# A change to a kernel

A Trainium2 kernel in Tile for eight cores. Each change is traced through the code before it is run; then its result is given, and at the end why.

## The inputs

From the reference program:

~~~python
D_MODEL = 2048
BATCH = 1
SEQ = 256
DEPTH = 2
N_MIXERS = 2
N_A_LAYERS = (DEPTH + 1) // 2
N_B_LAYERS = DEPTH // 2
SWA_HEADS = 32
SWA_KV_HEADS = 4
SWA_HEAD_DIM = D_MODEL // SWA_HEADS
SWA_GROUP = SWA_HEADS // SWA_KV_HEADS
SWA_WINDOW = 128
SWA_BLOCK = SWA_WINDOW
SWA_QKV_COLS = (SWA_HEADS + 2 * SWA_KV_HEADS) * SWA_HEAD_DIM
DIFF_HEADS = 16
DIFF_HEAD_DIM = D_MODEL // (2 * DIFF_HEADS)
DIFF_V_DIM = 2 * DIFF_HEAD_DIM
Q_BLOCK = 128
MEM_LEN = 256
X_HEADS = 4
X_HEAD_DIM = 128
X_WIDTH = X_HEADS * X_HEAD_DIM
D_FF = 5632
CONV_WIDTH = 3
RMS_EPS = 1e-6
NEG_INF = -1e30
kernel_name = "hybrid_swa_sink_diffattn_memxattn_convffn"
_drawn_inputs = setup_float32
def setup_float32(seed: int = 0) -> dict:
    key = jax.random.key(0)
    ks = iter(jax.random.split(key, 32))
    f32 = jnp.float32
    def normal(shape, scale):
        return jax.random.normal(next(ks), shape, f32) * scale
    def gain(shape):
        return 1.0 + normal(shape, 0.02)
    out_scale = (2.0 * DEPTH) ** -0.5
    return {
        "x": normal((BATCH, SEQ, D_MODEL), 1.0),
        "mem": normal((BATCH, MEM_LEN, D_MODEL), 1.0),
        "norm_mix": gain((DEPTH, D_MODEL)),
        "norm_cross": gain((DEPTH, D_MODEL)),
        "norm_mem": gain((DEPTH, D_MODEL)),
        "norm_ffn": gain((DEPTH, D_MODEL)),
        "norm_final": gain((D_MODEL,)),
        "swa_w_qkv": normal((N_A_LAYERS, D_MODEL, SWA_QKV_COLS), D_MODEL ** -0.5),
        "swa_w_o": normal((N_A_LAYERS, SWA_HEADS * SWA_HEAD_DIM, D_MODEL), (SWA_HEADS * SWA_HEAD_DIM) ** -0.5 * out_scale),
        "swa_sinks": normal((N_A_LAYERS, SWA_HEADS), 0.5),
        "diff_w_qkv": normal((N_B_LAYERS, D_MODEL, 3 * D_MODEL), D_MODEL ** -0.5),
        "diff_w_o": normal((N_B_LAYERS, DIFF_HEADS * DIFF_V_DIM, D_MODEL), (DIFF_HEADS * DIFF_V_DIM) ** -0.5 * out_scale),
        "diff_lambda_q1": normal((N_B_LAYERS, DIFF_HEAD_DIM), 0.1),
        "diff_lambda_k1": normal((N_B_LAYERS, DIFF_HEAD_DIM), 0.1),
        "diff_lambda_q2": normal((N_B_LAYERS, DIFF_HEAD_DIM), 0.1),
        "diff_lambda_k2": normal((N_B_LAYERS, DIFF_HEAD_DIM), 0.1),
        "diff_subln": gain((N_B_LAYERS, DIFF_V_DIM)),
        "x_w_q": normal((DEPTH, D_MODEL, X_WIDTH), D_MODEL ** -0.5),
        "x_w_kv": normal((DEPTH, D_MODEL, 2 * X_WIDTH), D_MODEL ** -0.5),
        "x_w_o": normal((DEPTH, X_WIDTH, D_MODEL), X_WIDTH ** -0.5 * out_scale),
        "ffn_w_up": normal((DEPTH, D_MODEL, 2 * D_FF), D_MODEL ** -0.5),
        "ffn_conv_w": normal((DEPTH, CONV_WIDTH, 2 * D_FF), CONV_WIDTH ** -0.5),
        "ffn_conv_b": normal((DEPTH, 2 * D_FF), 0.02),
        "ffn_w_down": normal((DEPTH, D_FF, D_MODEL), D_FF ** -0.5 * out_scale),
    }
def setup_float32(seed=0):
    import zlib
    import numpy as np
    out = dict(_drawn_inputs(seed))
    spreads = {}
    factors = {'norm_mix': 4.917,
     'norm_cross': 8.0,
     'norm_mem': 8.0,
     'norm_ffn': 4.617,
     'norm_final': 2.787,
     'swa_sinks': 3.119,
     'diff_lambda_q2': 8.0,
     'diff_subln': 8.0,
     'ffn_conv_b': 4.715}
    for name, (base, spread) in spreads.items():
        noise = np.random.default_rng([zlib.crc32(name.encode()), seed]).standard_normal(out[name].shape)
        drawn = base * np.exp(spread * noise) if base else spread * noise
        out[name] = __import__('jax').numpy.asarray(drawn.astype(out[name].dtype))
    for name, factor in factors.items():
        out[name] = (out[name] * factor).astype(out[name].dtype)
    return out
def setup_inputs():
    return {k: jnp.asarray(v).astype(jnp.bfloat16) for k, v in setup_float32(0).items()}
~~~

## The kernel

This version passes the check below. Parts that the changes do not touch are left out, as marked.

~~~python
import math
import numpy as np
import concourse.bass as bass
from concourse import mybir
BF = mybir.dt.bfloat16
F32 = mybir.dt.float32
F16 = mybir.dt.float16
ALU = mybir.AluOpType
ACT = mybir.ActivationFunctionType
# ... lines 10 to 15 stand in the diff
LAMBDA_INIT = 0.8 - 0.6 * math.exp(-0.3 * 1)
def input_shard_spec():
    return {
        "swa_w_o": (None, ALL, None),
        "swa_sinks": (None, ALL),
        "diff_w_o": (None, ALL, None),
        "ffn_w_down": (None, ALL, None),
    }
def _distance_tables():
    i = np.arange(128)[:, None].astype(np.float32)
    j = np.arange(128)[None, :].astype(np.float32)
    masked = np.float32(1e30)
    cur = np.where(i >= j, i - j, masked)
    swa_prev = np.where(j > i, i - j + 128, masked)
    full_prev = i - j + 128
    return np.concatenate([swa_prev, cur, full_prev], axis=1).astype(np.float32)
def _slope_table():
    t = np.zeros((8, 8), np.float32)
    for r in range(8):
        for k in range(4):
            t[r, k] = -(2.0 ** (-8.0 * (4 * r + k + 1) / 32))
        for k in range(2):
            t[r, 4 + k] = -(2.0 ** (-8.0 * (2 * r + k + 1) / 16))
    return t
def kernel(tc, ins, outs):
    nc = tc.nc
    from contextlib import ExitStack
    with ExitStack() as es:
        _body(tc, nc, ins, outs[0], es)
def _body(tc, nc, ins, out, es):
    V, S, T, G = nc.vector, nc.scalar, nc.tensor, nc.gpsimd
    const = es.enter_context(tc.sbuf_pool(name="const", bufs=1))
    wp = es.enter_context(tc.sbuf_pool(name="wp", bufs=1))
    wk = es.enter_context(tc.sbuf_pool(name="wk", bufs=2))
# ... lines 50 to 70 stand in the diff
        nc.sync.dma_start(out=t[:], in_=src.rearrange("(a p) n -> p a n", p=128))
        return t
    def w4(src):
        shape = [128, src.shape[0] // 128, src.shape[1]]
        t = wp.tile(shape, BF, name="w4", tag="w4", bufs=WB4)
        nc.sync.dma_start(out=t[:], in_=src.rearrange("(a p) n -> p a n", p=128))
        return t
    dist_d = nc.inline_tensor(_distance_tables(), name="dist_tab")
    slope_d = nc.inline_tensor(_slope_table(), name="slope_tab")
    ident_d = nc.inline_tensor(np.eye(128, dtype=np.float32), name="ident_tab")
    identf = ctile([128, 128], F32, "identf")
    S.dma_start(out=identf[:], in_=ident_d[:, :])
    g_nat = ctile([128, 128], BF, "g_nat")
    for n, key in enumerate(("norm_mix", "norm_cross", "norm_mem", "norm_ffn")):
        S.dma_start(out=g_nat[32 * n:32 * n + 32, :], in_=ins[key][:, :].rearrange("l (a p) -> (l a) p", p=128))
    gf_nat = ctile([16, 128], BF, "gf_nat")
    S.dma_start(out=gf_nat[:], in_=ins["norm_final"][:].rearrange("(a p) -> a p", p=128))
    ident = ctile([128, 128], BF, "ident")
    V.tensor_copy(ident[:], identf[:])
    ones_d = ctile([128, 128], F32, "ones_d")
    V.memset(ones_d[:], 1.0 / 2048)
    ones_v = ctile([128, 128], BF, "ones_v")
    V.memset(ones_v[:], 1.0 / 128)
# ... lines 94 to 100 stand in the diff
    G_MIX, G_CROSS, G_MEM, G_FFN, G_FIN = 0, 2, 4, 6, 8
    wq_src = ins["swa_w_qkv"][0]
    w_q0 = w8(wq_src[:, bass.ds(pid * 256, 256)])
    w_kv0 = wp.tile([128, 16, 128], BF, name="w4", tag="w4", bufs=WB4)
    hp = pid // 2
    nc.sync.dma_start(out=w_kv0[:, :, 0:64], in_=wq_src[:, bass.ds(hp * 64 + 2048, 64)].rearrange("(a p) n -> p a n", p=128))
    nc.sync.dma_start(out=w_kv0[:, :, 64:128], in_=wq_src[:, bass.ds(hp * 64 + 2304, 64)].rearrange("(a p) n -> p a n", p=128))
    dist = ctile([128, 384], F32, "dist")
    S.dma_start(out=dist[:], in_=dist_d[:, :])
    slope = ctile([128, 8], F32, "slope")
    G.dma_start(out=slope[:], in_=slope_d[bass.ds(pidg, 1), :].partition_broadcast(128) if False else slope_d[bass.ds(pidg, 1), :].broadcast_to([128, 8]))
    sinkb16 = ctile([128, 4], BF, "sinkb16")
    G.dma_start(out=sinkb16[:], in_=ins["swa_sinks"][:, :].broadcast_to([128, 4]))
    sinkb = ctile([128, 4], F32, "sinkb")
    V.tensor_copy(sinkb[:], sinkb16[:])
    bm0 = ctile([128, 4, 256], F32, "bm0")
    for k in range(4):
        V.tensor_scalar(bm0[:, k, :], dist[:, 0:256], slope[:, k:k + 1], None, ALU.mult)
    bm1 = ctile([128, 2, 256], F32, "bm1")
    lq = ctile([128, 4, 64], BF, "lq")
    for n, key in enumerate(("diff_lambda_q1", "diff_lambda_k1", "diff_lambda_q2", "diff_lambda_k2")):
        G.dma_start(out=lq[:, n, :], in_=ins[key][:, :].broadcast_to([128, 64]))
    gsub16 = ctile([128, 1], BF, "gsub16")
    G.dma_start(out=gsub16[:], in_=ins["diff_subln"][0, :].rearrange("(p o) -> p o", o=1))
    gsub = ctile([128, 1], F32, "gsub")
    lamv = ctile([128, 4], F32, "lamv")
    cw_nat = ctile([88, 128], BF, "cw_nat")
    for l in range(2):
        b0 = 44 * l
        for kind in range(2):
            base = pidg * 704 + 5632 * kind
            G.dma_start(
                out=cw_nat[b0 + 15 * kind:b0 + 15 * kind + 15, :],
                in_=ins["ffn_conv_w"][l, :, bass.ds(base, 640)].rearrange("k (c p) -> k c p", p=128),
            )
            G.dma_start(
                out=cw_nat[b0 + 30:b0 + 33, 64 * kind:64 * kind + 64],
                in_=ins["ffn_conv_w"][l, :, bass.ds(base + 640, 64)],
            )
            G.dma_start(
                out=cw_nat[b0 + 33 + 5 * kind:b0 + 38 + 5 * kind, :],
                in_=ins["ffn_conv_b"][l, bass.ds(base, 640)].rearrange("(c p) -> c p", p=128),
            )
            G.dma_start(
                out=cw_nat[b0 + 43:b0 + 44, 64 * kind:64 * kind + 64],
                in_=ins["ffn_conv_b"][l:l + 1, bass.ds(base + 640, 64)],
            )
    cw = ctile([128, 88], F32, "cw")
    ag_q = [ctile([128, 8, 256], F16, f"ag_q{X}") for X in range(2)]
    ag_f = ag_q
    a2a_o = [ctile([128, 8, 512], F16, f"a2a_o{X}") for X in range(2)]
    a2a_f = [t[:].rearrange("p r f -> p (r f)")[:, 0:2048].rearrange("p (r f) -> p r f", r=8) for t in a2a_o]
    kvall = [ctile([128, 8, 192], F32, "kvall0"), ctile([128, 8, 256], F16, "kvall1")]
    kall = [kvall[0][:, :, 0:128], kvall[1][:, :, 0:128]]
    vall = [kvall[0][:].bitcast(F16)[:, :, 256:384], kvall[1][:, :, 128:256]]
    evout = [t[:].rearrange("p r f -> p (r f)").bitcast(BF) for t in ag_q]
# ... lines 157 to 164 stand in the diff
    def gather(dst, src, pattern="R p f -> S p R f"):
        sem = cc.sems[used[0]]
        used[0] += 1
        inc = cc.remote_dma_broadcast_einops(dst, src[:], remote_sem=sem, repeat=pattern)
        cc.wait_inc(sem, inc, acquire=[dst])
    def alltoall(dst, src):
        dst = dst[:]
        sem = cc.sems[used[0]]
        used[0] += 1
        inc = cc.remote_dma_broadcast_einops(dst, src[:], remote_sem=sem, rearrange="R p S f -> S p R f")
        cc.wait_inc(sem, inc, acquire=[dst])
    h = [ctile([128, 256], F32, f"h{X}") for X in range(2)]
    def kt(t, a):
        return t[:].rearrange("p r (a t) -> p r a t", a=16)[:, :, a, :]
    def rstd_rows(t):
        junk = wk.tile([128, 2048], BF, name="junk", tag="send")
        ms = wk.tile([128, 1], F32, name="ms", tag="ms")
        S.activation(junk[:], t[:], ACT.Square, accum_out=ms[:])
        ln = wk.tile([128, 1], F32, name="lnr", tag="lnr")
        S.activation(ln[:], ms[:], ACT.Ln, bias=eps[:], scale=1.0 / 2048)
        r = wk.tile([128, 1], F32, name="rr", tag="rr")
        S.activation(r[:], ln[:], ACT.Exp, scale=-0.5)
        return r
    def split_diag(r):
        hi = wk.tile([128, 128], BF, name="dgh", tag="dgh", bufs=1)
        V.tensor_scalar(hi[:], ident[:], r[:], None, ALU.mult)
        lo = wk.tile([128, 128], BF, name="dgl", tag="dgl", bufs=1)
# ... lines 192 to 198 stand in the diff
                T.matmul(ps[:, 128 * k:128 * k + 128], t[:, 128 * a:128 * a + 128], dg[n][:], start=(n == 0), stop=(n == 1))
        return ps[:].rearrange("p (a t) -> p a t", a=4)
    def gained(dst_hi, dst_lo, ps, gi, q):
        g = gT[:, gi, 4 * q:4 * q + 4].unsqueeze(2).broadcast_to([128, 4, 128])
# ... lines 203 to 240 stand in the diff
            V.tensor_tensor(dst, hg[:], rb, ALU.mult)
        else:
            V.tensor_tensor(hg[:], hg[:], rb, ALU.mult)
# ... lines 244 to 261 stand in the diff
                    T.matmul(ps[:, 128 * k:128 * k + 128], lhs(j, a), rhs(j), start=(j == 0), stop=(j == nk - 1))
            d = None if split else send[:].rearrange("p s (a t) -> p a s t", a=16)[:, 4 * q:4 * q + 4]
            src = ps[:].rearrange("p (a s t) -> p a s t", a=4, s=8)
            if split:
                d, dl = [
                    send[:, :, 256 * n:256 * n + 256].rearrange("p s (a t) -> p a s t", a=16)[:, 4 * q:4 * q + 4]
                    for n in range(2)
                ]
                S.copy(d, src)
                V.tensor_tensor(dl, src, d, ALU.subtract)
            elif (q + alt) % 2 == 0:
                V.tensor_copy(d, src)
            else:
                S.copy(d, src)
        alltoall(dst, send)
    kz0 = ctile([128, 2, 256], F32, "kz0")
    v0 = ctile([128, 2, 2, 64], F16, "v0")
    kz1 = ctile([128, 2, 2, 256], F16, "kz1")
# ... lines 280 to 324 stand in the diff
        return qT
# ... lines 326 to 372 stand in the diff
        for m in range(2):
            eng = V.tensor_copy if m == 0 else S.copy
            eng(
# ... lines 376 to 388 stand in the diff
        return qT
# ... lines 390 to 445 stand in the diff
        for a in range(16):
            T.matmul(ps[:, 128:256], memT[l][:, a, :], wv[:, a, :], start=(a == 0), stop=(a == 15))
        if l == 0:
            kv = wk.tile([128, 192], F32, name="kvs0", tag="kvs", bufs=1)
            vd = kv[:].bitcast(F16)[:, 256:384]
        else:
            kv = wk.tile([128, 256], F16, name="kvs1", tag="kvs", bufs=1)
            vd = kv[:, 128:256]
        S.mul(kv[:, 0:128], ps[:, 0:128], 128.0 ** -0.5)
        S.copy(vd, ps[:, 128:256])
        gather(kvall[l][:], kv)
    qz = [[ctile([128, 4, 128], (F32, F16)[l], f"qz{l}{X}") for X in range(2)] for l in range(2)]
    for X in range(2):
        for l in range(2):
            G.memset(qz[l][X][:], 0.0)
    def cross(X, l, wq, wo):
        n = 2 - l
        if l == 0:
# ... lines 464 to 472 stand in the diff
        qd = qz[l][X][:].rearrange("p c n -> p (c n)")
        qd = bass.AP(tensor=qd.tensor, offset=qd.offset, ap=[qd.ap[0], [160, 4], [1, 16]])
        pq = ps[:, 0:128].rearrange("p (c t) -> p c t", c=4)
# ... lines 476 to 510 stand in the diff
    act5 = [ctile([128, 128], F16, f"act5_{X}") for X in range(2)]
    for X in range(2):
        G.memset(act5[X][:], 0.0)
    def ffn(X, l, wg, wu, wd):
        hn = ag_f[X]
        if X == 0:
            uu[l] = wk.tile([128, 11, 258], F16, name="uu", tag="uu", bufs=1)
            G.memset(uu[l][:, :, 0:2], 0.0)
        u = uu[l]
        off = 2 + 128 * X
        b0 = 44 * l
        ab = wk.tile([128, 11, 128], F16, name="ab", tag="ab")
        def wcol(kind, c):
            w = (wg, wu)[kind][c // 2]
            return lambda a: w[:, a, 128 * (c % 2):128 * (c % 2) + (128 if c < 5 else 64)]
        def conv(slot, ps_ap, w_of, bias):
            acc = wk.tile([128, 128], F32, name="acc", tag="acc", bufs=4)
            S.activation(acc[:], ps_ap, ACT.Identity, bias=cw[:, bias:bias + 1], scale=cw[:, w_of(2):w_of(2) + 1])
            V.scalar_tensor_tensor(acc[:], u[:, slot, off - 1:off + 127], cw[:, w_of(1):w_of(1) + 1], acc[:], ALU.mult, ALU.add)
            V.scalar_tensor_tensor(ab[:, slot, :], u[:, slot, off - 2:off + 126], cw[:, w_of(0):w_of(0) + 1], acc[:], ALU.mult, ALU.add)
        def gate(g, n, up, dst):
            gm = wk.tile([128, 3, 128], F16, name="gm", tag="gm")
            e = wk.tile([128, 3, 128], F32, name="ge", tag="ge", bufs=1)
            p = g.shape[0]
# ... lines 535 to 539 left out
            V.tensor_tensor(dst, g, up, ALU.mult)
            V.tensor_tensor(dst, dst, gmv, ALU.mult)
        act = wk.tile([128, 5, 128], F16, name="act", tag="act")
        for c in range(6):
            ps = psum("pf")
            if c < 5:
                for kind in range(2):
                    w = wcol(kind, c)
                    for a in range(16):
                        T.matmul(ps[:, 128 * kind:128 * kind + 128], w(a), kt(hn, a), start=(a == 0), stop=(a == 15))
                S.copy(u[:, c:c + 6:5, off:off + 128], ps[:, 0:256].rearrange("p (k t) -> p k t", k=2))
                for kind in range(2):
                    conv(5 * kind + c, ps[:, 128 * kind:128 * kind + 128], lambda k, kind=kind: b0 + 15 * kind + 5 * k + c, b0 + 33 + 5 * kind + c)
            else:
                wmix = wmix_of(wg, wu)
                for a in range(16):
                    T.matmul(ps[:, 0:128], wmix(a), kt(hn, a), start=(a == 0), stop=(a == 15))
                S.copy(u[:, 10, off:off + 128], ps[:, 0:128])
                conv(10, ps[:, 0:128], lambda k: b0 + 30 + k, b0 + 43)
            if c == 2:
                gate(ab[:, 0:3, :], 3, ab[:, 5:8, :], act[:, 0:3, :])
# ... lines 561 to 567 stand in the diff
            X, lambda j, a: wd[j][:, 0, 128 * a:128 * a + 128],
            lambda j: act[:, j, :] if j < 5 else act5[X][:], 6, a2a_f[X], X, "pf",
        )
    def wmix_of(wg, wu):
        w = wg[2]
        return lambda a: w[:, a, 128:256]
    def load_ffn(l):
        src = ins["ffn_w_up"][l]
        wg, wu = [], []
        for n in range(3):
            for kind, lst in ((0, wg), (1, wu)):
                base = 5632 * kind + 256 * n
                if n < 2:
                    lst.append(w8(src[:, bass.ds(pid * 704 + base, 256)]))
                else:
                    t = wp.tile([128, 16, 256], BF, name="w8", tag="w8", bufs=WB8)
                    if kind == 0:
                        nc.sync.dma_start(out=t[:, :, 0:192], in_=src[:, bass.ds(pid * 704 + base, 192)].rearrange("(a p) n -> p a n", p=128))
                        lst.append(t)
                    else:
                        nc.sync.dma_start(out=t[:, :, 0:128], in_=src[:, bass.ds(pid * 704 + base, 128)].rearrange("(a p) n -> p a n", p=128))
                        nc.sync.dma_start(out=wg[2][:, :, 192:256], in_=src[:, bass.ds(pid * 704 + base + 128, 64)].rearrange("(a p) n -> p a n", p=128))
                        lst.append(t)
        wd = []
        for c in range(6):
            t = wp.tile([128, 1, 2048], BF, name="w4", tag="w4", bufs=WB4)
            if c < 5:
                nc.sync.dma_start(out=t[:, 0, :], in_=ins["ffn_w_down"][l, 128 * c:128 * c + 128, :])
            else:
                G.memset(t[64:128, 0, :], 0.0)
                nc.sync.dma_start(out=t[0:64, 0, :], in_=ins["ffn_w_down"][l, 640:704, :])
            wd.append(t)
        return wg, wu, wd
# ... lines 601 to 645 stand in the diff
    for k in range(2):
        V.tensor_scalar(bm1[:, k, 0:128], dist[:, 256:384], slope[:, 4 + k:5 + k], None, ALU.mult)
        V.tensor_scalar(bm1[:, k, 128:256], dist[:, 128:256], slope[:, 4 + k:5 + k], None, ALU.mult)
    V.tensor_scalar(gsub[:], gsub16[:], 1.0 - LAMBDA_INIT, None, ALU.mult)
    lp = ctile([128, 2, 64], F32, "lp")
    for n in range(2):
        V.tensor_tensor(lp[:, n, :], lq[:, 2 * n, :], lq[:, 2 * n + 1, :], ALU.mult)
    ls = ctile([128, 2], F32, "ls")
    V.tensor_reduce(ls[:], lp[:], AX.X, ALU.add)
    le = ctile([128, 2], F32, "le")
    S.activation(le[:], ls[:], ACT.Exp)
    V.memset(lamv[:], 1.0)
    for k in (1, 3):
        V.tensor_tensor(lamv[:, k:k + 1], le[:, 1:2], le[:, 0:1], ALU.subtract)
        V.tensor_scalar(lamv[:, k:k + 1], lamv[:, k:k + 1], -LAMBDA_INIT, None, ALU.add)
# ... lines 661 to 676 stand in the diff
    after_ffn(0, 1)
    after_ffn(1, 1)
~~~

## The check

Each version is built for the chip and then run in the instruction-level simulator with its race detector on. The run must end, and the outputs must be finite and agree with the reference within bounds. A version can fail by a data race, a semaphore race, a deadlock, NaN or inf, wrong values, a read of memory that it has not written, or a refusal by the build. The simulator fills memory that was never written with NaN and refuses most reads of bytes that still belong to an earlier tile. Tile gives a tile its slot at its first write; tiles of one tag take their slots in the order in which the code first writes them, while other ready work may be reordered; a deadlock over slots is found when the kernel is built.

## Change 1, to the kernel above

~~~diff
--- before.py
+++ after.py
@@ -10,6 +10,7 @@
 AX = mybir.AxisListType
 WB8 = 6
 WB4 = 7
+SHARED_SLOT = {'o32': 'hg', 'qT0': 'qT', 'oT0': 'oT', 'mine': 'hnc', 'y': 'hnc', 'kvT': 'vT', 'cP': 'P', 'cPT': 'PT', 'cD': 'D', 'sq': 'vT'}
 GROUPS = [list(range(8))]
 ALL = ("core_a", "core_b", "hbm")
 EPS = 1e-6
@@ -50,21 +51,22 @@
     pp = es.enter_context(tc.psum_pool(name="pp", bufs=8))
     def ctile(shape, dt, name):
         return const.tile(shape, dt, name=name)
-    def psum(tag="ps"):
-        return pp.tile([128, 512], F32, name=tag, tag=tag, bufs={"ps": 5, "pf": 3}[tag])
+    def wt(shape, dt, name, X):
+        tag = SHARED_SLOT.get(name, name)
+        return wk.tile(shape, dt, name=f"{name}{X}", tag=f"{tag}{X}", bufs=1)
+    def psum(tag):
+        return pp.tile([128, 512], F32, name=tag, tag=tag, bufs={"p0": 3, "p1": 3, "pf": 2}[tag])
     S.preload_act_table_set("natural_log_exp_and_others")
     pid = nc.sync.partition_id()
     pidg = nc.gpsimd.partition_id()
-    xt = []
+    xs = wp.tile([32, 2048], BF, name="xsh", tag="w4", bufs=WB4)
     for X in range(2):
-        t = wp.tile([128, 2048], BF, name="xt", tag="w4", bufs=WB4)
-        nc.sync.dma_start(out=t[:], in_=ins["x"][0, X * 128:(X + 1) * 128, :])
-        xt.append(t)
-    xs = []
-    for X in range(2):
-        t = wp.tile([16, 2048], BF, name="xsh", tag="w4", bufs=WB4)
-        nc.sync.dma_start(out=t[:], in_=ins["x"][0, bass.ds(pid * 16 + X * 128, 16), :])
-        xs.append(t)
+        nc.sync.dma_start(out=xs[16 * X:16 * X + 16, :], in_=ins["x"][0, bass.ds(pid * 16 + X * 128, 16), :])
+    mt = wp.tile([128, 2048], BF, name="mt", tag="w4", bufs=WB4)
+    nc.sync.dma_start(out=mt[:], in_=ins["mem"][0, bass.ds((pid % 2) * 128, 128), :])
+    mem_lo = wp.tile([128, 16, 128], F16, name="mlo", tag="w4", bufs=WB4)
+    G.memset(mem_lo[:, 0, 0:1], 0.0)
+    hn0 = [wp.tile([128, 8, 512], F16, name=f"hn0_{X}", tag="w8", bufs=WB8) for X in range(2)]
     def w8(src):
         shape = [128, src.shape[0] // 128, src.shape[1]]
         t = wp.tile(shape, BF, name="w8", tag="w8", bufs=WB8)
@@ -94,7 +96,7 @@
     eps = ctile([128, 1], F32, "eps")
     V.memset(eps[:], EPS)
     gT = ctile([128, 9, 16], F32, "gT")
-    ps = psum()
+    ps = psum("pf")
     T.matmul(ps[:, 0:128], g_nat[:], ident[:], start=True, stop=True)
     T.matmul(ps[:, 128:144], gf_nat[:], ident[0:16, 0:16], start=True, stop=True)
     V.tensor_copy(gT[:].rearrange("p n a -> p (n a)"), ps[:, 0:144])
@@ -157,8 +159,8 @@
     cc = es.enter_context(
         tc.collective(
             replica_groups=GROUPS,
-            shared_outs=[t[:] for t in (*ag_q, *a2a_o, *kvall)],
-            sems=18,
+            shared_outs=[t[:] for t in (*hn0, *ag_q, *a2a_o, *kvall)],
+            sems=20,
         )
     )
     used = [0]
@@ -192,7 +194,7 @@
         V.scalar_tensor_tensor(lo[:], ident[:], r[:], hi[:], ALU.mult, ALU.subtract)
         return hi, lo
     def transposed_scaled(t, dg, q):
-        ps = psum()
+        ps = psum("pf")
         for k in range(4):
             a = 4 * q + k
             for n in range(2):
@@ -203,38 +205,37 @@
         if dst_lo is None:
             V.tensor_tensor(dst_hi[:, 4 * q:4 * q + 4, :], ps, g, ALU.mult)
             return
-        t32 = wk.tile([128, 4, 128], F32, name="t32", tag="t32", bufs=1)
+        t32 = wk.tile([128, 4, 128], F32, name="t32", tag="ge", bufs=1)
         V.tensor_tensor(t32[:], ps, g, ALU.mult)
         S.copy(dst_hi[:, 4 * q:4 * q + 4, :], t32[:])
         V.tensor_tensor(dst_lo[:, 4 * q:4 * q + 4, :], t32[:], dst_hi[:, 4 * q:4 * q + 4, :], ALU.subtract)
-    hn0 = [None, None]
+    def init_resid():
+        ps = psum("p0")
+        for a in range(16):
+            T.matmul(ps[:, 32 * a:32 * a + 32], xs[:, 128 * a:128 * a + 128], ident[0:32, 0:32], start=True, stop=True)
+        for X in range(2):
+            eng = V.tensor_copy if X == 0 else S.copy
+            eng(h[X][:].rearrange("p (a t) -> p a t", a=16), ps[:].rearrange("p (a x t) -> p x a t", a=16, x=2)[:, X])
     def init_half(X):
-        dg = split_diag(rstd_rows(xt[X]))
-        lo = wp.tile([128, 16, 128], F16, name="hlo", tag="w4", bufs=WB4)
-        hi = ag_q[X][:].rearrange("p r f -> p (r f)").rearrange("p (a t) -> p a t", a=16)
-        for q in range(4):
-            gained(hi, lo, transposed_scaled(xt[X], dg, q), G_MIX, q)
-        hn0[X] = (hi, lo)
-    def init_resid(X):
-        ps = psum()
-        for a in range(16):
-            T.matmul(ps[:, 16 * a:16 * a + 16], xs[X][:, 128 * a:128 * a + 128], ident[0:16, 0:16], start=True, stop=True)
-        V.tensor_copy(h[X][:], ps[:, 0:256])
+        both = wt([128, 2, 256], F16, "hnc", X)
+        hi, lo = [both[:, n].rearrange("p (a t) -> p a t", a=16) for n in range(2)]
+        norm_local(X, G_MIX, hi, lo)
+        gather(hn0[X][:], both[:].rearrange("p n f -> p (n f)"))
     def norm_local(X, gi, dst, lo=None):
-        sq = wk.tile([128, 256], F32, name="sqf", tag="ln2", bufs=1)
+        sq = wt([128, 256], F32, "ln2", X)
         S.activation(sq[:], h[X][:], ACT.Square)
-        red = wk.tile([128, 16], F32, name="red", tag="red")
+        red = wt([128, 16], F32, "red", X)
         V.tensor_reduce(red[:], sq[:].rearrange("p (a t) -> p t a", a=16), AX.X, ALU.add)
-        ps = psum()
+        ps = psum(f"p{X}")
         T.matmul(ps[:, 0:16], ones_d[:], red[:], start=True, stop=True)
-        hg = wk.tile([128, 16, 16], F32, name="hg", tag="hg", bufs=1)
+        hg = wt([128, 16, 16], F32, "hg", X)
         V.tensor_tensor(
             hg[:], h[X][:].rearrange("p (a t) -> p a t", a=16),
             gT[:, gi, :].unsqueeze(2).broadcast_to([128, 16, 16]), ALU.mult,
         )
-        ln = wk.tile([128, 16], F32, name="lnl", tag="lnl")
+        ln = wt([128, 16], F32, "lnl", X)
         S.activation(ln[:], ps[:, 0:16], ACT.Ln, bias=eps[:])
-        r = wk.tile([128, 16], F32, name="rl", tag="rl")
+        r = wt([128, 16], F32, "rl", X)
         S.activation(r[:], ln[:], ACT.Exp, scale=-0.5)
         rb = r[:].unsqueeze(1).broadcast_to([128, 16, 16])
         if lo is None:
@@ -244,18 +245,18 @@
             S.copy(dst, hg[:])
             V.tensor_tensor(lo, hg[:], dst, ALU.subtract)
     def add_received(X, buf, n=1):
-        ps = psum()
+        ps = psum(f"p{X}")
         for r in range(8):
             for k in range(n):
                 T.matmul(ps[:, 0:256], ident[:], buf[:, r, 256 * k:256 * k + 256], start=(r == 0 and k == 0), stop=(r == 7 and k == n - 1))
         V.tensor_tensor(h[X][:], h[X][:], ps[:, 0:256], ALU.add)
-    def project_out(X, lhs, rhs, nk, dst, alt, tag="ps", split=False):
+    def project_out(X, lhs, rhs, nk, dst, alt, tag=None, split=False):
         if split:
             send = wk.tile([128, 8, 512], F16, name="send8", tag="send8", bufs=1)
         else:
             send = wk.tile([128, 8, 256], F16, name="send", tag="send")
         for q in range(4):
-            ps = psum(tag)
+            ps = psum(tag or f"p{X}")
             for k in range(4):
                 a = 4 * q + k
                 for j in range(nk):
@@ -280,45 +281,45 @@
     v1 = ctile([128, 2, 256], F16, "v1")
     G.memset(kz0[:], 0.0)
     G.memset(kz1[:], 0.0)
-    def softmax_heads(sc, kn, sink):
-        mx = wk.tile([128, 4], F32, name="mx", tag="mx")
+    def softmax_heads(X, sc, kn, sink):
+        mx = wt([128, 4], F32, "mx", X)
         V.tensor_reduce(mx[:], sc, AX.X, ALU.max)
         if sink:
             V.tensor_tensor(mx[:], mx[:], sinkb[:], ALU.max)
-        nm = wk.tile([128, 4], F32, name="nm", tag="nm")
+        nm = wt([128, 4], F32, "nm", X)
         V.tensor_scalar(nm[:], mx[:], -1.0, None, ALU.mult)
-        P = wk.tile([128, 4, 256], F16, name="P", tag="P")
-        sums = wk.tile([128, 4], F32, name="sums", tag="sums")
+        P = wt([128, 4, kn], F16, "P", X)
+        sums = wt([128, 4], F32, "sums", X)
         for k in range(4):
             S.activation(P[:, k, 0:kn], sc[:, k, :], ACT.Exp, bias=nm[:, k:k + 1], accum_out=sums[:, k:k + 1])
         if sink:
-            se = wk.tile([128, 4], F32, name="se", tag="se")
+            se = wt([128, 4], F32, "se", X)
             V.tensor_tensor(se[:], sinkb[:], nm[:], ALU.add)
             S.activation(se[:], se[:], ACT.Exp)
             V.tensor_tensor(sums[:], sums[:], se[:], ALU.add)
-        r = wk.tile([128, 4], F32, name="rs", tag="rs")
+        r = wt([128, 4], F32, "rs", X)
         V.reciprocal(r[:], sums[:])
         return P, r
-    def diags(r):
-        D = wk.tile([128, 4, 128], F16, name="D", tag="D", bufs=1)
+    def diags(X, r):
+        D = wt([128, 4, 128], F16, "D", X)
         for k in range(4):
             V.tensor_scalar(D[:, k, :], ident[:], r[:, k:k + 1], None, ALU.mult)
         return D
     def qkv0(X):
-        hn = hn0[X]
-        ps = psum()
+        hn = [hn0[X][:, :, 256 * n:256 * n + 256].rearrange("p r (a t) -> p a r t", a=16) for n in range(2)]
+        ps = psum(f"p{X}")
         for j in range(3):
             for a in range(16):
                 for n in range(2):
                     w = w_q0[:, a, 128 * j:128 * j + 128] if j < 2 else w_kv0[:, a, :]
-                    T.matmul(ps[:, 128 * j:128 * j + 128], w, hn[n][:, a, :], start=(a == 0 and n == 0), stop=(a == 15 and n == 1))
-        qT = wk.tile([128, 2, 128], F32, name="qT0", tag="qT0")
+                    T.matmul(ps[:, 128 * j:128 * j + 128], w, hn[n][:, a], start=(a == 0 and n == 0), stop=(a == 15 and n == 1))
+        qT = wt([128, 2, 128], F32, "qT0", X)
         S.mul(qT[:].rearrange("p j t -> p (j t)"), ps[:, 0:256], 0.125)
         V.tensor_copy(kz0[0:64, 0, 128 * X:128 * X + 128], ps[0:64, 256:384])
         V.tensor_copy(kz0[64:128, 1, 128 * X:128 * X + 128], ps[0:64, 256:384])
-        kvT = wk.tile([128, 128], F32, name="kvT", tag="kvT", bufs=1)
+        kvT = wt([128, 128], F32, "kvT", X)
         S.copy(kvT[:], ps[:, 256:384])
-        ps = psum()
+        ps = psum(f"p{X}")
         T.matmul(ps[:, 0:128], kvT[:], identf[:], start=True, stop=True)
         S.copy(v0[:, X, 0, :], ps[:, 64:128])
         V.tensor_tensor(v0[:, X, 1, :], ps[:, 64:128], v0[:, X, 0, :], ALU.subtract)
@@ -326,47 +327,47 @@
     def attn0(X, qT, wo):
         kn = 128 * (X + 1)
         lo = 128 * (1 - X)
-        sc = wk.tile([128, 4, 256], F32, name="sc", tag="sc", bufs=1)
-        for j in range(2):
-            ps = psum()
+        sc = wt([128, 4, kn], F32, "sc", X)
+        for j in range(2):
+            ps = psum(f"p{X}")
             for i in range(2):
                 T.matmul(ps[:, kn * i:kn * i + kn], qT[:, j, :], kz0[:, i, 0:kn], start=True, stop=True)
             V.tensor_tensor(
                 sc[:, 2 * j:2 * j + 2, 0:kn], ps[:, 0:2 * kn].rearrange("p (i k) -> p i k", i=2),
                 bm0[:, 2 * j:2 * j + 2, lo:256], ALU.add,
             )
-        P, r = softmax_heads(sc[:, :, 0:kn], kn, True)
-        PT = wk.tile([128, 2, 4, 128], F16, name="PT", tag="PT")
+        P, r = softmax_heads(X, sc[:, :, 0:kn], kn, True)
+        PT = wt([128, X + 1, 4, 128], F16, "PT", X)
         for b in range(X + 1):
-            ps = psum()
+            ps = psum(f"p{X}")
             for k in range(4):
                 T.matmul(ps[:, 128 * k:128 * k + 128], P[:, k, 128 * b:128 * b + 128], ident[:], start=True, stop=True)
             eng = V.tensor_copy if b == 0 else S.copy
             eng(PT[:, b].rearrange("p k t -> p (k t)"), ps[:])
-        ps = psum()
+        ps = psum(f"p{X}")
         for k in range(4):
             for b in range(X + 1):
                 for n in range(2):
                     T.matmul(ps[:, 64 * k:64 * k + 64], PT[:, b, k, :], v0[:, b, n, :], start=(b == 0 and n == 0), stop=(b == X and n == 1))
-        o = wk.tile([128, 4, 64], F32, name="o32", tag="o32", bufs=1)
+        o = wt([128, 4, 64], F32, "o32", X)
         V.tensor_tensor(o[:], ps[:, 0:256].rearrange("p (k c) -> p k c", k=4), r[:].unsqueeze(2).broadcast_to([128, 4, 64]), ALU.mult)
-        ps = psum()
+        ps = psum(f"p{X}")
         of = o[:].rearrange("p k c -> p (k c)")
         for j in range(2):
             T.matmul(ps[:, 128 * j:128 * j + 128], of[:, 128 * j:128 * j + 128], identf[:], start=True, stop=True)
-        oT = wk.tile([128, 4, 128], F16, name="oT0", tag="oT0", bufs=1)
+        oT = wt([128, 4, 128], F16, "oT0", X)
         S.copy(oT[:, 0:2].rearrange("p j t -> p (j t)"), ps[:, 0:256])
         V.tensor_tensor(oT[:, 2:4].rearrange("p j t -> p (j t)"), ps[:, 0:256], oT[:, 0:2].rearrange("p j t -> p (j t)"), ALU.subtract)
         project_out(X, lambda j, a: wo[j % 2][:, 0, 128 * a:128 * a + 128], lambda j: oT[:, j, :], 4, a2a_o[X], X, split=True)
     def qkv1(X, wq, wkk, wv):
         hn = ag_q[X]
-        qT = wk.tile([128, 2, 128], F16, name="qT", tag="qT")
-        ps = psum()
+        qT = wt([128, 2, 128], F16, "qT", X)
+        ps = psum(f"p{X}")
         for j in range(2):
             for a in range(16):
                 T.matmul(ps[:, 128 * j:128 * j + 128], wq[:, a, 128 * j:128 * j + 128], kt(hn, a), start=(a == 0), stop=(a == 15))
         S.mul(qT[:].rearrange("p j t -> p (j t)"), ps[:, 0:256], 0.125)
-        ps = psum()
+        ps = psum(f"p{X}")
         for j in range(2):
             for a in range(16):
                 T.matmul(ps[:, 128 * j:128 * j + 128], wkk[:, a, 128 * j:128 * j + 128], kt(hn, a), start=(a == 0), stop=(a == 15))
@@ -376,13 +377,13 @@
                 kz1[64 * m:64 * m + 64, :, m, 128 * X:128 * X + 128],
                 ps[64 * m:64 * m + 64, 0:256].rearrange("p (j t) -> p j t", j=2),
             )
-        ps = psum()
+        ps = psum(f"p{X}")
         for j in range(2):
             for a in range(16):
                 T.matmul(ps[:, 128 * j:128 * j + 128], wv[:, a, 128 * j:128 * j + 128], kt(hn, a), start=(a == 0), stop=(a == 15))
-        vT = wk.tile([128, 256], F16, name="vT", tag="vT")
+        vT = wt([128, 256], F16, "vT", X)
         S.copy(vT[:], ps[:, 0:256])
-        ps = psum()
+        ps = psum(f"p{X}")
         for j in range(2):
             T.matmul(ps[:, 128 * j:128 * j + 128], vT[:, 128 * j:128 * j + 128], ident[:], start=True, stop=True)
         V.tensor_copy(v1[:, X, :], ps[:, 0:256])
@@ -390,56 +391,51 @@
     def attn1(X, qT, wo):
         kn = 128 * (X + 1)
         lo = 128 * (1 - X)
-        sc = wk.tile([128, 4, 256], F32, name="sc", tag="sc", bufs=1)
-        for j in range(2):
-            ps = psum()
+        sc = wt([128, 4, kn], F32, "sc", X)
+        for j in range(2):
+            ps = psum(f"p{X}")
             for m in range(2):
                 T.matmul(ps[:, kn * m:kn * m + kn], qT[:, j, :], kz1[:, j, m, 0:kn], start=True, stop=True)
             V.tensor_tensor(
                 sc[:, 2 * j:2 * j + 2, 0:kn], ps[:, 0:2 * kn].rearrange("p (i k) -> p i k", i=2),
                 bm1[:, j, lo:256].unsqueeze(1).broadcast_to([128, 2, kn]), ALU.add,
             )
-        P, r = softmax_heads(sc[:, :, 0:kn], kn, False)
+        P, r = softmax_heads(X, sc[:, :, 0:kn], kn, False)
         V.tensor_tensor(r[:], r[:], lamv[:], ALU.mult)
-        D = diags(r)
-        AT = wk.tile([128, 2, 4, 128], F16, name="PT", tag="PT")
+        D = diags(X, r)
+        AT = wt([128, X + 1, 4, 128], F16, "PT", X)
         for b in range(X + 1):
-            ps = psum()
+            ps = psum(f"p{X}")
             for j in range(2):
                 for m in range(2):
                     T.matmul(ps[:, 128 * j:128 * j + 128], P[:, 2 * j + m, 128 * b:128 * b + 128], D[:, 2 * j + m, :], start=(m == 0), stop=(m == 1))
             eng = V.tensor_copy if b == 0 else S.copy
             eng(AT[:, b, 0:2].rearrange("p k t -> p (k t)"), ps[:, 0:256])
-        po = psum()
+        po = psum(f"p{X}")
         for j in range(2):
             for b in range(X + 1):
                 T.matmul(po[:, 128 * j:128 * j + 128], v1[:, b, 128 * j:128 * j + 128], AT[:, b, j, :], start=(b == 0), stop=(b == X))
-        sq = wk.tile([128, 256], BF, name="sq", tag="sq", bufs=1)
+        sq = wt([128, 256], BF, "sq", X)
         S.activation(sq[:], po[:, 0:256], ACT.Square)
-        pn = psum()
+        pn = psum(f"p{X}")
         T.matmul(pn[:, 0:256], ones_v[:], sq[:], start=True, stop=True)
-        ln = wk.tile([128, 256], F32, name="ln2", tag="ln2", bufs=1)
+        ln = wt([128, 256], F32, "ln2", X)
         S.activation(ln[:], pn[:, 0:256], ACT.Ln, bias=eps[:])
         S.activation(ln[:], ln[:], ACT.Exp, scale=-0.5)
-        oT = wk.tile([128, 2, 128], F16, name="oT", tag="oT")
+        oT = wt([128, 2, 128], F16, "oT", X)
         V.scalar_tensor_tensor(oT[:].rearrange("p j t -> p (j t)"), po[:, 0:256], gsub[:], ln[:], ALU.mult, ALU.mult)
         project_out(X, lambda j, a: wo[j][:, 0, 128 * a:128 * a + 128], lambda j: oT[:, j, :], 2, a2a_f[X], X)
-    mt = wp.tile([128, 2048], BF, name="mt", tag="w4", bufs=WB4)
-    def mem_prepare():
-        nc.sync.dma_start(out=mt[:], in_=ins["mem"][0, bass.ds((pid % 2) * 128, 128), :])
-    memT2 = wk.tile([128, 2, 16, 128], F16, name="memT2", tag="uu", bufs=1)
+    memT2 = wt([128, 2, 16, 128], F16, "uu", X)
     memT = [memT2[:, l] for l in range(2)]
     def mem_norm():
         dg = split_diag(rstd_rows(mt))
-        lo = wk.tile([128, 16, 128], F16, name="mlo", tag="send8", bufs=1)
         for q in range(4):
             ps = transposed_scaled(mt, dg, q)
-            gained(memT[0], lo, ps, G_MEM, q)
+            gained(memT[0], mem_lo, ps, G_MEM, q)
             gained(memT[1], None, ps, G_MEM + 1, q)
-        return lo
-    def mem_kv(l, wkk, wv, lo):
-        parts = [memT[l], lo][:2 - l]
-        ps = psum()
+    def mem_kv(l, wkk, wv):
+        parts = [memT[l], mem_lo][:2 - l]
+        ps = psum("pf")
         for a in range(16):
             for n, m in enumerate(parts):
                 T.matmul(ps[:, 0:128], wkk[:, a, :], m[:, a, :], start=(a == 0 and n == 0), stop=(a == 15 and n == 1 - l))
@@ -464,9 +460,9 @@
             add_received(X, a2a_o[X], 2)
         else:
             add_received(X, a2a_f[X])
-        hn = wk.tile([128, 16, 32], F16, name="hnc", tag="hnc")
+        hn = wt([128, 16, 32], F16, "hnc", X)
         norm_local(X, G_CROSS + l, hn[:, :, 0:16], hn[:, :, 16:32] if l == 0 else None)
-        ps = psum()
+        ps = psum(f"p{X}")
         for c in range(4):
             for a in range(16):
                 T.matmul(ps[:, 32 * c:32 * c + 16 * n], wq[a // 8][:, a % 8, 128 * c:128 * c + 128], hn[:, a, 0:16 * n], start=(a == 0), stop=(a == 15))
@@ -476,35 +472,35 @@
         V.tensor_copy(qd, pq[:, :, 0:16])
         if l == 0:
             V.tensor_tensor(qd, qd, pq[:, :, 16:32], ALU.add)
-        ps = psum()
+        ps = psum(f"p{X}")
         for c in range(4):
             T.matmul(ps[:, 0:256], qz[l][X][:, c, :], kall[l][:, 2 * c:2 * c + 2, :], start=(c == 0), stop=(c == 3))
-        mx = wk.tile([128, 1], F32, name="cmx", tag="cmx")
+        mx = wt([128, 1], F32, "cmx", X)
         V.tensor_reduce(mx[:], ps[:, 0:256], AX.X, ALU.max, negate=True)
-        P = wk.tile([128, 256], F16, name="cP", tag="cP")
-        sm = wk.tile([128, 1], F32, name="csm", tag="csm")
+        P = wt([128, 256], F16, "cP", X)
+        sm = wt([128, 1], F32, "csm", X)
         S.activation(P[:], ps[:, 0:256], ACT.Exp, bias=mx[:], accum_out=sm[:])
-        r = wk.tile([128, 1], F32, name="crs", tag="crs")
+        r = wt([128, 1], F32, "crs", X)
         V.reciprocal(r[:], sm[:])
-        D = wk.tile([128, 128], F16, name="cD", tag="cD")
+        D = wt([128, 128], F16, "cD", X)
         V.tensor_scalar(D[:], ident[:], r[:], None, ALU.mult)
-        ps = psum()
+        ps = psum(f"p{X}")
         for b in range(2):
             T.matmul(ps[:, 128 * b:128 * b + 128], P[:, 128 * b:128 * b + 128], D[:], start=True, stop=True)
-        PT = wk.tile([128, 2, 128], F16, name="cPT", tag="cPT")
+        PT = wt([128, 2, 128], F16, "cPT", X)
         V.tensor_copy(PT[:].rearrange("p b t -> p (b t)"), ps[:, 0:256])
-        ps = psum()
+        ps = psum(f"p{X}")
         for c in range(4):
             for b in range(2):
                 T.matmul(ps[:, 16 * c:16 * c + 16], vall[l][:, 2 * c + b, :], PT[:, b, 32 * c:32 * c + 16], start=(b == 0), stop=(b == 1))
-        oT = wk.tile([128, 4, 16], F16, name="coT", tag="coT")
+        oT = wt([128, 4, 16], F16, "coT", X)
         S.copy(oT[:].rearrange("p c t -> p (c t)"), ps[:, 0:64])
-        ps = psum()
+        ps = psum(f"p{X}")
         for a in range(16):
             for c in range(4):
                 T.matmul(ps[:, 16 * a:16 * a + 16], wo[c][:, 0, 128 * a:128 * a + 128], oT[:, c, :], start=(c == 0), stop=(c == 3))
         V.tensor_tensor(h[X][:], h[X][:], ps[:, 0:256], ALU.add)
-        mine = wk.tile([128, 256], F16, name="mine", tag="mine")
+        mine = wt([128, 256], F16, "mine", X)
         norm_local(X, G_FFN + l, mine[:].rearrange("p (a t) -> p a t", a=16))
         gather(ag_f[X][:], mine)
     uu = [None, None]
@@ -561,7 +557,7 @@
             elif c == 4:
                 gate(ab[:, 3:5, :], 2, ab[:, 8:10, :], act[:, 3:5, :])
             elif c == 5:
-                up5 = wk.tile([64, 1, 128], F16, name="up5", tag="up5")
+                up5 = wk.tile([64, 1, 128], F16, name="up5", tag="up5", bufs=1)
                 S.copy(up5[:, 0, :], ab[64:128, 10, :])
                 gate(ab[0:64, 10:11, :], 1, up5[:], act5[X][0:64].unsqueeze(1))
         project_out(
@@ -601,45 +597,47 @@
     def after_ffn(X, l):
         add_received(X, a2a_f[X])
         if l == 0:
-            mine = wk.tile([128, 256], F16, name="mine", tag="mine")
+            mine = wt([128, 256], F16, "mine", X)
             norm_local(X, G_MIX + 1, mine[:].rearrange("p (a t) -> p a t", a=16))
             gather(ag_q[X][:], mine)
         else:
-            y = wk.tile([128, 16, 16], F16, name="y", tag="y")
+            y = wt([128, 16, 16], F16, "y", X)
             norm_local(X, G_FIN, y[:])
             ys = wk.tile([16, 2048], BF, name="ys", tag="send")
             for q in range(4):
-                ps = psum()
+                ps = psum(f"p{X}")
                 for k in range(4):
                     T.matmul(ps[0:16, 128 * k:128 * k + 128], y[:, 4 * q + k, :], ident[:], start=True, stop=True)
                 eng = V.tensor_copy if q % 2 == 0 else S.copy
                 eng(ys[:, 512 * q:512 * q + 512], ps[0:16, :])
             gather(evout[X], ys, "R p f -> S (R p) f")
             nc.sync.dma_start(out=out[0, 128 * X:128 * X + 128, :], in_=evout[X])
+    def load_xkv(l):
+        return [w4(ins["x_w_kv"][l, :, bass.ds(hp * 128 + 512 * n, 128)]) for n in range(2)]
+    def load_xq(l):
+        return [w8(ins["x_w_q"][l, 1024 * n:1024 * n + 1024, :]) for n in range(2)]
+    def load_xo(l):
+        return [w4(ins["x_w_o"][l, 128 * c:128 * c + 128, :]) for c in range(4)]
+    init_resid()
     init_half(0)
+    init_half(1)
+    wkv0 = load_xkv(0)
+    w_o0 = [w4(ins["swa_w_o"][0, 128 * j:128 * j + 128, :]) for j in range(2)]
+    w_xq0 = load_xq(0)
+    w_xo0 = load_xo(0)
+    wkv1 = load_xkv(1)
+    mem_norm()
     qT_a = qkv0(0)
-    init_half(1)
-    w_o0 = [w4(ins["swa_w_o"][0, 128 * j:128 * j + 128, :]) for j in range(2)]
-    mem_prepare()
-    wkv = []
-    for l in range(2):
-        wkv.append([w4(ins["x_w_kv"][l, :, bass.ds(hp * 128 + 512 * n, 128)]) for n in range(2)])
-        if l == 0:
-            w_xq0 = [w8(ins["x_w_q"][0, 1024 * n:1024 * n + 1024, :]) for n in range(2)]
-            w_xo0 = [w4(ins["x_w_o"][0, 128 * c:128 * c + 128, :]) for c in range(4)]
-    init_resid(0)
-    init_resid(1)
     attn0(0, qT_a, w_o0)
     qT_b = qkv0(1)
-    mem_lo = mem_norm()
-    mem_kv(0, *wkv[0], mem_lo)
-    mem_kv(1, *wkv[1], mem_lo)
+    mem_kv(0, *wkv0)
     attn0(1, qT_b, w_o0)
-    ps = psum()
+    cross(0, 0, w_xq0, w_xo0)
+    mem_kv(1, *wkv1)
+    ps = psum("pf")
     T.matmul(ps[:, 0:88], cw_nat[:], ident[0:88, 0:88], start=True, stop=True)
     V.tensor_copy(cw[:], ps[:, 0:88])
     ffn0_w = load_ffn(0)
-    cross(0, 0, w_xq0, w_xo0)
     cross(1, 0, w_xq0, w_xo0)
     ffn(0, 0, *ffn0_w)
     ffn(1, 0, *ffn0_w)
@@ -661,16 +659,16 @@
     wd_src = ins["diff_w_qkv"][0]
     w1 = [w8(wd_src[:, bass.ds(pid * 256 + 2048 * n, 256)]) for n in range(3)]
     w_o1 = [w4(ins["diff_w_o"][0, 128 * j:128 * j + 128, :]) for j in range(2)]
-    w_xq1 = [w8(ins["x_w_q"][1, 1024 * n:1024 * n + 1024, :]) for n in range(2)]
-    w_xo1 = [w4(ins["x_w_o"][1, 128 * c:128 * c + 128, :]) for c in range(4)]
+    w_xq1 = load_xq(1)
+    w_xo1 = load_xo(1)
+    ffn1_w = load_ffn(1)
     after_ffn(0, 0)
     qT_a = qkv1(0, *w1)
     attn1(0, qT_a, w_o1)
-    ffn1_w = load_ffn(1)
-    cross(0, 1, w_xq1, w_xo1)
     after_ffn(1, 0)
     qT_b = qkv1(1, *w1)
     attn1(1, qT_b, w_o1)
+    cross(0, 1, w_xq1, w_xo1)
     cross(1, 1, w_xq1, w_xo1)
     ffn(0, 1, *ffn1_w)
     ffn(1, 1, *ffn1_w)
~~~

### Trace

1. Hunks, in order.
 - A map of shared tags.
 - `wt` gives one-slot tags per X. PSUM tags become p0: 3, p1: 3, pf: 2.
 - `xs` is one [32,2048] tile. `mt`, `mem_lo` and `hn0` go into w4, w4 and w8.
 - `hn0` joins `shared_outs`; sems go from 18 to 20.
 - `t32` moves to tag `ge`.
 - `init_resid` and `init_half` are rewritten: the norm is taken locally, then gathered.
 - Attention and cross tiles go through `wt`.
 - `qkv0` reads the gathered layout.
 - `memT2 = wt(..., "uu", X)` at body level.
 - `up5` gets one buffer.
 - The main sequence is reordered, `load_ffn(1)` and `cross(0, 1)` included.

2. PSUM total: 3+3+2 = 8 tiles of 512 fp32, 2 KiB each, which is the 8 banks the Trainium skill gives per partition. Most live tiles of one tag: `attn1` holds `po` while `pn` is in use, two of three. `transposed_scaled` holds one `pf` until both `gained` calls have read it, one of two. No holder needs a third bank.

3. `init_resid`: for a=0 the columns are 0:32, for a=7 224:256, for a=15 480:512, all in one bank. Both operands have K=32 at partition 0. Every matmul has start=True; does that wipe earlier columns? Only has_written bits are cleared, not data, and nothing accumulates here. The view `(a x t)` at `[:, X]` is [128,16,16], matching `h[X]`. `xs` rows 16X..16X+15 are filled by two DMAs, so all 32 are written. V and S read the one bank; Tile serialises a same-bank pair of two engines within a tile.

4. `init_half`: `both` is [128,2,256] F16, and hi and lo are [128,16,16] views. `norm_local` takes the branch with `lo`: `S.copy(dst, hg[:])`, then the subtract. `h[X]` is written by `init_resid()`, which is called first. The source is 512 columns and the destination [128,8,512], so each rank fills one row r.
 `qkv0` takes `256 * n:256 * n + 256` as `p a r t`, and `hn[n][:, a]` is [128,8,16]. The token is 16r+t, matching the load offset `pid * 16 + X * 128`. Values agree.

5. Are 20 semaphores enough? Alltoalls: attn0 2, attn1 2, ffn 4, so 8. Gathers: init 2, mem_kv 2, cross 4, after_ffn 4, so 12. The sum is 20, each index used once.

6. Remote writes into `hn0`, in rotating tag w8. First-write order: `w_q0`, hn0_0, hn0_1, `w_xq0` twice, which is five of six slots. Could a remote write strike an older tile? Each slot is in its first use. Reuse by `load_ffn(0)` comes after the local reads in `qkv0`, which follow `cc.wait_inc(sem, inc, acquire=[dst])`, hence after all ranks' data. How the collective treats a shared tile from a rotating pool is not printed, so no fault can rest on it.

7. Tag w4, seven slots. Order: xs, mt, mem_lo (by its memset), w_kv0, wkv0 twice, w_o0[0]; then w_o0[1] needs xs freed by `init_resid`. The four w_xo0 and wkv1[0] need five releases: mt (mem_norm), w_kv0 (qkv0(1)), mem_lo and wkv0 twice (mem_kv(0)). None of those waits for w_xo0. wkv1[1] needs a w_o0 slot after `attn0(1)`, and `mem_kv(1)` is traced later. The six `wd` get the other w_o0, wkv1 twice, then w_xo0 slots after `cross(1, 0)`; `ffn(0, 0)` reads them after that. No cycle.

8. Tag w8 on `load_ffn(0)`: the free slot, w_q0, hn0_0 and hn0_1 serve four tiles; the last two take w_xq0 after `cross(1, 0)`. Again the reader comes later.

9. `load_ffn(1)` is earlier. After w1 (3) and w_xq1 (2), one w8 slot is left; three more come after `qkv1(1)`, two after `cross(1, 1)`. In w4, w_o1 and w_xo1 hold six, `wd[0]` takes the seventh, two follow `attn1(1)`, three `cross(1, 1)`. Could the waiting loads or `G.memset(t[64:128, 0, :], 0.0)` block a gather on which those releases depend? Previously they already stood ahead of `after_ffn(1, 0)` and both crosses and waited for these same releases, so the move adds no new kind of dependence; slot-starved instructions may be passed by other ready work. `ffn(0, 1)` comes after both crosses.

10. Shared one-slot tags. `hnc`: in `cross`, `hn` is last read by the q matmuls before `mine` is first written. `vT`/`sq`: vT is read into v1 before `attn1` writes sq. `hg`/`o32`: norm_local has ended before o. `P`, `D`, `PT` of cross come after that X's attention, and qT0/qT are a layer apart. `ln2` in norm_local is reduced before anything else claims it. No tile waits for itself.

11. `memT2` uses X outside a function. Is X bound there? The `xs` loop leaves X = 1, so the tag is `uu1`, apart from the ffn's `uu`. The 8192 bytes are then no longer shared, so space matters. In wk, changes per partition: ln2 +1024, P -2048, D +512, qT -1024, vT group -1024, sc +2048, PT -2048, uu +5696, hnc group -2048, ge -1536, up5 -256. The net is -704; hg and oT cancel, wp and const keep their sizes. The stray tag wastes room but fits.

12. Shapes: `P` is [128,4,kn], indexed to kn. PT holds X+1 blocks, read for b ≤ X. Two-dimensional cross tiles are smaller than their slots. `mem_lo` is fully written by four `gained` calls before `mem_kv(0)`. `cross(0, 0)` reads kall[0], gathered in `mem_kv(0)`, traced earlier.

13. Cross-core reuse of `ag_q`: its first writer is now `cross(X, 0)`. The layer-1 gather follows ffn alltoalls from all ranks, and `cross(0, 1)`'s gather follows attn1(0)'s alltoall, after `qkv1(0)` reads everywhere. Ordered.

14. Weighing: no printed line leads to a failure. The riskiest new access is the remote write into `hn0`'s rotating slots, closed by the first use of those slots and by `acquire=[dst]`. The forecast is a pass, with remaining doubt over the collective's handling of those tiles and over slot scheduling.

Verdict before the run: it passes the check (chance of passing: 77 in 100).

### Result

The version passed the check.

## Why change 1 passed

A near version deadlocked:

~~~text
concourse.bass_interp.DeadlockException: Deadlock detected!
Tile t32_330 (needed by I-331, InstTensorTensor from kernel.py::208) is waiting for a slot of tag 'ge' of pool 'wk' (bufs=1); all of that tag's slots are held by t32_316.
Tile pf_349 (needed by I-350, InstMatmult from kernel.py::200) is waiting for a slot of tag 'pf' (without tag= or offset=, a tile's tag is its name) of pool 'pp' (bufs=2); all of that tag's slots are held by pf_321, pf_335.
Tile uu_3057 (needed by I-3058, InstMemset from kernel.py::513) is waiting for a slot of tag 'uu' (without tag= or offset=, a tile's tag is its name) of pool 'wk' (bufs=1); all of that tag's slots are held by uu_1396.
[cut]
~~~

From that version to this one:

~~~diff
--- before.py
+++ after.py
@@ -66,4 +66,5 @@
     nc.sync.dma_start(out=mt[:], in_=ins["mem"][0, bass.ds((pid % 2) * 128, 128), :])
     mem_lo = wp.tile([128, 16, 128], F16, name="mlo", tag="w4", bufs=WB4)
+    G.memset(mem_lo[:, 0, 0:1], 0.0)
     hn0 = [wp.tile([128, 8, 512], F16, name=f"hn0_{X}", tag="w8", bufs=WB8) for X in range(2)]
     def w8(src):
~~~

The delicate place is tag `w4`, seven slots. The settled Tile rule decides: a tile takes its slot at its first write, in code order. `G.memset(mem_lo[:, 0, 0:1], 0.0)` makes `mem_lo` third: xs, mt, mem_lo, w_kv0, wkv0 twice, w_o0[0]. Every later tile then waits only for readers that can run: w_o0[1] takes the slot of xs, and the four w_xo0 and wkv1[0] take those of mt, w_kv0, mem_lo and wkv0 twice.

Without that line, `mem_lo` is first written inside `mem_norm`, after all the loads. The first seven are xs, mt, w_kv0, wkv0 twice and w_o0 twice; w_xo0 (four), wkv1 (two) and then `mem_lo` need all seven released. But wkv0 is released by `mem_kv(0, *wkv0)`, which reads `mem_lo`: a cycle.

The message fits. t32_316 is likely held because its last reader is the subtract into `dst_lo`, which lacks a slot; t32_330 waits for it, and pf_349 finds pf_321 and pf_335 held by products not yet consumed. The uu_3057 line is likely downstream. The printed part of the message names no `w4` tile, so that link comes from the code. The deadlock is found in the build, so no program reaches a chip.

The trace in hindsight. Step 7 decided it. It places "mem_lo (by its memset)" third and counts the releases correctly: five for w_xo0 and wkv1[0], then a w_o0 slot for wkv1[1]. It does not say what happens without the memset.

Recounted: 20 semaphores (8 and 12), a net of -704 bytes in wk, five of six `w8` slots, and 1+2+3 = 6 slots for the last `wd`.

Step 6 left open how the collective treats a shared tile in a rotating pool, which is not printed; the pass settles that for the checker. Step 9's doubt about the earlier `load_ffn(1)` is settled likewise. Step 14 gave the greatest risk to `hn0`, while the near run shows that the `w4` order was the fragile place.

To carry over. When a change places a tile in a shared rotating tag, list that tag's tiles by first write, not by `tile()` call. Then check that no tile waits for a slot whose release needs a reader of that same tile.
